# Front of the kernel: reordered input transposes, PSUM bank assignment for the modulation rows, filler matmuls, and a split of the first three projections into upper and lower passes

A Trainium2 kernel in raw Bass, reviewed for correctness before it was run.

## The reference

~~~python
import math
import jax, jax.numpy as jnp
from jax import lax
import numpy as np
D_MODEL = 1024
BATCH = 1
SEQ = 512
DEPTH = 1
HEAD_DIM = 64
SB_HEADS = 8
SB_WIDTH = SB_HEADS * HEAD_DIM
RW_HEADS = 8
RW_WIDTH = RW_HEADS * HEAD_DIM
DECAY_LORA = 64
ICLR_LORA = 64
GATE_LORA = 160
N_BRANCHES = 2
SHIFT_WIDTH = 3 * RW_WIDTH + DECAY_LORA + ICLR_LORA + GATE_LORA
IN_COLS = 3 * SB_WIDTH + SHIFT_WIDTH + N_BRANCHES * D_MODEL
N_GROUPS = 4
EXPERTS_PER_GROUP = 8
N_EXPERTS = N_GROUPS * EXPERTS_PER_GROUP
TOP_K_IN_GROUP = 2
D_EXPERT = 512
Q_BLOCK = 128
NORM_EPS = 1e-6
GN_EPS = 64e-5
L2_EPS = 1e-12
kernel_name = 'hybrid_stickbreak_rwkv7_hmoe_block'
def rmsnorm(x, g):
    xf = x.astype(jnp.float32)
    inv = lax.rsqrt(jnp.mean(xf * xf, axis=-1, keepdims=True) + NORM_EPS)
    return (xf * inv).astype(x.dtype) * g
def stick_breaking_attention(q, k, v):
    seq_len = q.shape[2]
    scale = 1.0 / math.sqrt(q.shape[-1])
    outs = []
    for i in range(seq_len // Q_BLOCK):
        q0 = i * Q_BLOCK
        n_keys = q0 + Q_BLOCK
        qb = q[:, :, q0:n_keys].astype(jnp.float32)
        kb = k[:, :, :n_keys].astype(jnp.float32)
        vb = v[:, :, :n_keys].astype(jnp.float32)
        z = jnp.einsum('bhqd,bhkd->bhqk', qb, kb) * scale
        t_idx = q0 + jnp.arange(Q_BLOCK)[:, None]
        s_idx = jnp.arange(n_keys)[None, :]
        strict = s_idx < t_idx
        log_keep = jnp.where(strict, jax.nn.log_sigmoid(-z), 0.0)
        later = lax.cumsum(log_keep, axis=3, reverse=True) - log_keep
        att = jnp.where(strict, jnp.exp(jax.nn.log_sigmoid(z) + later), 0.0)
        outs.append(jnp.einsum('bhqk,bhkd->bhqd', att, vb).astype(v.dtype))
    return jnp.concatenate(outs, axis=2)
def token_shift(p, mu):
    prev = jnp.pad(p[:, :-1], ((0, 0), (1, 0), (0, 0)))
    return p + mu * (prev - p)
def rwkv7_time_mix(cols, shift_mu, w0, w_decay_up, a0, w_iclr_up, w_gate_up, k_k, k_a, r_k, lnx_w, lnx_b):
    b, s, _ = cols.shape
    xs = token_shift(cols, shift_mu)
    r, k, v, wd, ad, gd = jnp.split(
        xs, [RW_WIDTH, 2 * RW_WIDTH, 3 * RW_WIDTH, 3 * RW_WIDTH + DECAY_LORA,
             3 * RW_WIDTH + DECAY_LORA + ICLR_LORA], axis=-1)
    w = -jax.nn.softplus(-(w0 + jnp.tanh(wd) @ w_decay_up)) - 0.5
    decay = jnp.exp(-jnp.exp(w.astype(jnp.float32)))
    a = jax.nn.sigmoid(a0 + ad @ w_iclr_up)
    g = jax.nn.sigmoid(gd) @ w_gate_up
    kk = k * k_k
    k = k * (1.0 + (a - 1.0) * k_a)
    def heads(t):
        return t.astype(jnp.float32).reshape(b, s, RW_HEADS, HEAD_DIM)
    r_h, k_h, v_h, a_h, kk_h, dec_h = heads(r), heads(k), heads(v), heads(a), heads(kk), heads(decay)
    kk_h = kk_h / jnp.maximum(jnp.sqrt(jnp.sum(kk_h * kk_h, axis=-1, keepdims=True)), L2_EPS)
    vec_a = -kk_h
    vec_b = kk_h * a_h
    def step(state, inp):
        r_t, dec_t, k_t, v_t, a_t, b_t = inp
        sa = jnp.einsum('bhvk,bhk->bhv', state, a_t)
        state = (state * dec_t[:, :, None, :] + sa[..., None] * b_t[:, :, None, :]
                 + v_t[..., None] * k_t[:, :, None, :])
        return state, jnp.einsum('bhvk,bhk->bhv', state, r_t)
    tm = lambda t: jnp.moveaxis(t, 1, 0)
    state0 = jnp.zeros((b, RW_HEADS, HEAD_DIM, HEAD_DIM), jnp.float32)
    _, y = lax.scan(step, state0, (tm(r_h), tm(dec_h), tm(k_h), tm(v_h), tm(vec_a), tm(vec_b)))
    y = jnp.moveaxis(y, 0, 1)
    mean = jnp.mean(y, axis=-1, keepdims=True)
    var = jnp.mean(jnp.square(y - mean), axis=-1, keepdims=True)
    yn = ((y - mean) * lax.rsqrt(var + GN_EPS)).reshape(b, s, RW_WIDTH)
    yn = yn * lnx_w.astype(jnp.float32) + lnx_b.astype(jnp.float32)
    bonus = jnp.sum(r_h * k_h * r_k.astype(jnp.float32), axis=-1, keepdims=True) * v_h
    out = (yn + bonus.reshape(b, s, RW_WIDTH)) * g.astype(jnp.float32)
    return out.astype(cols.dtype)
def hybrid_mixer(h, w_in, gate_bias, shift_mu, w0, w_decay_up, a0, w_iclr_up, w_gate_up,
                 k_k, k_a, r_k, lnx_w, lnx_b, w_o_sb, w_o_rw, w_out):
    b, s, _ = h.shape
    p = h @ w_in
    q, k, v, rw_cols, gate_logits = jnp.split(
        p, [SB_WIDTH, 2 * SB_WIDTH, 3 * SB_WIDTH, 3 * SB_WIDTH + SHIFT_WIDTH], axis=-1)
    to_bhsd = lambda t: t.reshape(b, s, SB_HEADS, HEAD_DIM).transpose(0, 2, 1, 3)
    y_sb = stick_breaking_attention(to_bhsd(q), to_bhsd(k), to_bhsd(v))
    y_sb = y_sb.transpose(0, 2, 1, 3).reshape(b, s, SB_WIDTH)
    y_rw = rwkv7_time_mix(rw_cols, shift_mu, w0, w_decay_up, a0, w_iclr_up, w_gate_up,
                          k_k, k_a, r_k, lnx_w, lnx_b)
    gates = jax.nn.sigmoid(gate_logits + gate_bias)
    g_sb, g_rw = jnp.split(gates, 2, axis=-1)
    merged = g_sb * (y_sb @ w_o_sb) + g_rw * (y_rw @ w_o_rw)
    return merged @ w_out
def hierarchical_moe(h, w_group, w_router, w_up1, w_up3, w_down):
    b, s, d = h.shape
    t = h.reshape(b * s, d)
    n = t.shape[0]
    group_logits = (t @ w_group).astype(jnp.float32)
    group_prob = jax.nn.softmax(group_logits, axis=-1)
    group_sel = jnp.argmax(group_logits, axis=-1)
    group_w = jnp.max(group_prob, axis=-1, keepdims=True)
    expert_logits = (t @ w_router).astype(jnp.float32).reshape(n, N_GROUPS, EXPERTS_PER_GROUP)
    in_group = jnp.einsum('nge,ng->ne', expert_logits, jax.nn.one_hot(group_sel, N_GROUPS, dtype=jnp.float32))
    top_p, top_i = lax.top_k(jax.nn.softmax(in_group, axis=-1), TOP_K_IN_GROUP)
    top_p = top_p / jnp.sum(top_p, axis=-1, keepdims=True)
    expert_ids = group_sel[:, None] * EXPERTS_PER_GROUP + top_i
    combine = jnp.sum(jax.nn.one_hot(expert_ids, N_EXPERTS, dtype=jnp.float32)
                      * (group_w * top_p)[..., None], axis=1).astype(t.dtype)
    y = jnp.zeros_like(t)
    for e in range(N_EXPERTS):
        hid = jax.nn.silu(t @ w_up1[e]) * (t @ w_up3[e])
        y = y + combine[:, e:e + 1] * (hid @ w_down[e])
    return y.reshape(b, s, d)
def setup_inputs(seed: int = 0) -> dict:
    key = jax.random.key(seed)
    ks = jax.random.split(key, 32)
    f32 = jnp.float32
    L = DEPTH
    def nrm(k, shape, scale):
        return jax.random.normal(k, shape, f32) * scale
    return {
        'x': nrm(ks[0], (BATCH, SEQ, D_MODEL), 1.0),
        'c': nrm(ks[1], (BATCH, D_MODEL), 1.0),
        'w_mod': nrm(ks[2], (L, D_MODEL, 6 * D_MODEL), 0.5 * D_MODEL ** -0.5),
        'b_mod': nrm(ks[3], (L, 6 * D_MODEL), 0.01),
        'norm_gains': 1.0 + nrm(ks[4], (L, 4, D_MODEL), 0.02),
        'w_in': nrm(ks[5], (L, D_MODEL, IN_COLS), D_MODEL ** -0.5),
        'gate_bias': nrm(ks[6], (L, N_BRANCHES * D_MODEL), 0.01),
        'shift_mu': jax.random.uniform(ks[7], (L, SHIFT_WIDTH), f32),
        'w0': nrm(ks[8], (L, RW_WIDTH), 0.5),
        'w_decay_up': nrm(ks[9], (L, DECAY_LORA, RW_WIDTH), 0.5 * DECAY_LORA ** -0.5),
        'a0': nrm(ks[10], (L, RW_WIDTH), 0.1),
        'w_iclr_up': nrm(ks[11], (L, ICLR_LORA, RW_WIDTH), ICLR_LORA ** -0.5),
        'w_gate_up': nrm(ks[12], (L, GATE_LORA, RW_WIDTH), GATE_LORA ** -0.5),
        'k_k': 0.85 + nrm(ks[13], (L, RW_WIDTH), 0.05),
        'k_a': 1.0 + nrm(ks[14], (L, RW_WIDTH), 0.05),
        'r_k': nrm(ks[15], (L, RW_HEADS, HEAD_DIM), 0.1),
        'lnx_w': 1.0 + nrm(ks[16], (L, RW_WIDTH), 0.02),
        'lnx_b': nrm(ks[17], (L, RW_WIDTH), 0.01),
        'w_o_sb': nrm(ks[18], (L, SB_WIDTH, D_MODEL), SB_WIDTH ** -0.5),
        'w_o_rw': nrm(ks[19], (L, RW_WIDTH, D_MODEL), RW_WIDTH ** -0.5),
        'w_out': nrm(ks[20], (L, D_MODEL, D_MODEL), D_MODEL ** -0.5),
        'w_group': nrm(ks[21], (L, D_MODEL, N_GROUPS), D_MODEL ** -0.5),
        'w_router': nrm(ks[22], (L, D_MODEL, N_EXPERTS), D_MODEL ** -0.5),
        'w_up1': nrm(ks[23], (L, N_EXPERTS, D_MODEL, D_EXPERT), D_MODEL ** -0.5),
        'w_up3': nrm(ks[24], (L, N_EXPERTS, D_MODEL, D_EXPERT), D_MODEL ** -0.5),
        'w_down': nrm(ks[25], (L, N_EXPERTS, D_EXPERT, D_MODEL), D_EXPERT ** -0.5),
    }
def reference(x, c, w_mod, b_mod, norm_gains, w_in, gate_bias, shift_mu, w0, w_decay_up, a0,
              w_iclr_up, w_gate_up, k_k, k_a, r_k, lnx_w, lnx_b, w_o_sb, w_o_rw, w_out,
              w_group, w_router, w_up1, w_up3, w_down):
    for l in range(DEPTH):
        mod = jax.nn.silu(c) @ w_mod[l] + b_mod[l]
        sh1, sc1, gt1, sh2, sc2, gt2 = [m[:, None, :] for m in jnp.split(mod, 6, axis=-1)]
        h = rmsnorm(x, norm_gains[l, 0]) * (1.0 + sc1) + sh1
        y = hybrid_mixer(h, w_in[l], gate_bias[l], shift_mu[l], w0[l], w_decay_up[l], a0[l],
                         w_iclr_up[l], w_gate_up[l], k_k[l], k_a[l], r_k[l], lnx_w[l], lnx_b[l],
                         w_o_sb[l], w_o_rw[l], w_out[l])
        x = x + gt1 * rmsnorm(y, norm_gains[l, 1])
        h = rmsnorm(x, norm_gains[l, 2]) * (1.0 + sc2) + sh2
        y = hierarchical_moe(h, w_group[l], w_router[l], w_up1[l], w_up3[l], w_down[l])
        x = x + gt2 * rmsnorm(y, norm_gains[l, 3])
    return x
_drawn_inputs = setup_inputs
def setup_inputs(seed=0):
    import zlib
    import numpy as np
    out = dict(_drawn_inputs(seed))
    spreads = {}
    factors = {'gate_bias': 7.372, 'k_k': 4.407, 'lnx_w': 3.122, 'lnx_b': 8.0}
    for name, (base, spread) in spreads.items():
        noise = np.random.default_rng([zlib.crc32(name.encode()), seed]).standard_normal(out[name].shape)
        drawn = base * np.exp(spread * noise) if base else spread * noise
        out[name] = __import__('jax').numpy.asarray(drawn.astype(out[name].dtype))
    for name, factor in factors.items():
        out[name] = (out[name] * factor).astype(out[name].dtype)
    return out
~~~

## The kernel before

This version passed the check below.

Parts that the change does not touch are left out, as marked.

~~~python
from contextlib import ExitStack
import numpy as np
import concourse.bass as bass
from concourse import mybir
F32 = mybir.dt.float32
F32R = mybir.dt.float32r
I32 = mybir.dt.int32
ALU = mybir.AluOpType
ACT = mybir.ActivationFunctionType
AX = mybir.AxisListType.X
P = 128
T = 512
D = 1024
KD = D // P
NT = T // P
W = 512
FT = W // P
HD = 64
NH = 8
C = 64
NCH = T // C
E = 32
EG = 8
NG = 4
CAP = 64
NSET = 3
LOOPED = 30
MAXO = 18
LAST = LOOPED + MAXO
MAXB = LAST + E - LOOPED
NOWHERE = 4096
DECAY = float(np.exp(-0.5))
BIG = 1e30
COL_Q, COL_K, COL_V = 0, W, 2 * W
COL_RW = 3 * W
COL_LORA = COL_RW + 3 * W
N_LORA = 288
COL_GATE = COL_LORA + N_LORA
OFF = [0, 512, 1024, 896]
WID = [T - P * j for j in range(NT)]
ZW = 1280
# ... lines 42 to 44 left out
CONST = {}
# ... lines 46 to 49 left out
NCONST = _at
NEARLY = CONST["ntri"][0]
_rows = [("mu", 15), ("w0", 4), ("a0", 4), ("kk", 4), ("ka", 4), ("rk", 4), ("lnw", 4), ("lnb", 4), ("gb", 16),
         ("bl", 32), ("gl", 24)]
NROW = sum(w for _, w in _rows)
_pw = _rows + [("c", 8), ("bmod", 16), ("g0", 8), ("silc", 8), ("omka", 4), ("A1", 8), ("SH1", 8), ("ss", 16), ("rs", 16),
               ("modc", 32)]
PAR = {}
# ... lines 58 to 61 left out
NPAR = _at
# ... lines 63 to 91 left out
def build(nc, x, c, w_mod, b_mod, gains, w_in, gate_bias, shift_mu, w0, w_decay_up, a0, w_iclr_up, w_gate_up,
# ... lines 93 to 95 left out
    with ctx:
        def sb(name, shape, dt=F32):
            return ctx.enter_context(nc.sbuf_tensor(name, shape, dt))
        def sem(name):
            return ctx.enter_context(nc.semaphore(name))
        h2_dram = nc.dram_tensor("h2_rows", [T, D], F32, kind="Internal").ap()
        mod_dram = nc.dram_tensor("late_rows", [4, D], F32, kind="Internal").ap()
# ... lines 103 to 105 left out
        with (nc.sbuf_tensor("results", [P, D], F32R) as yo, nc.sbuf_tensor("key_rows", [P, 2, T], F32) as key_rows,
              nc.sbuf_tensor("key_diagonals", [P, 2, NT, P], F32) as key_diag):
            pass
        with nc.sbuf_tensor("h2_tiles", [P, 2, D], F32) as h2tok:
            pass
        h_lo_first = sb("h_lower_first", [P, 6, T], F32R)
        with (nc.sbuf_tensor("w_upper", [P, 3, KD, P], F32R) as w_hi, nc.sbuf_tensor("h_lower_last", [P, 2, T], F32R) as h_lo_last,
              nc.sbuf_tensor("w_lower1", [P, 4096], F32R) as w_lo1, nc.sbuf_tensor("w_lower2", [P, 4096], F32R) as w_lo2,
              nc.sbuf_tensor("between0", [P, 6 * 2048], F32), nc.sbuf_tensor("wo1_lower", [P, KD, T], F32R) as wo1_lower,
              nc.sbuf_tensor("between1", [P, 7 * 2048], F32), nc.sbuf_tensor("h_upper", [P, KD, T], F32R) as h_hi):
            pass
        with nc.sbuf_tensor("m_lower", [P, KD, T], F32R) as m_lower:
            pass
        with (nc.sbuf_tensor("over0", [P, 4096], F32), nc.sbuf_tensor("wo0_lower", [P, KD, 512], F32R) as wo0_lower,
              nc.sbuf_tensor("over1", [P, 4096 + 1024], F32), nc.sbuf_tensor("m_upper0", [P, 2, 512], F32R) as m_upper0,
              nc.sbuf_tensor("beside_rows", [P, 2048], F32), nc.sbuf_tensor("m_upper2", [P, 4, 512], F32R) as m_upper2,
              nc.sbuf_tensor("over2", [P, 6 * 2048], F32), nc.sbuf_tensor("wo0_upper0", [P, 4, 512], F32R) as wo0_upper0,
              nc.sbuf_tensor("over3", [P, 2048], F32), nc.sbuf_tensor("wo0_upper1", [P, 4, 512], F32R) as wo0_upper1,
              nc.sbuf_tensor("over4", [P, 2048], F32), nc.sbuf_tensor("m_upper1", [P, 2, 512], F32R) as m_upper1,
              nc.sbuf_tensor("over5", [P, 3072], F32), nc.sbuf_tensor("wo1_upper", [P, KD, 512], F32R) as wo1_upper):
            pass
        with (nc.sbuf_tensor("on0", [P, 3 * 4096 + 2048], F32), nc.sbuf_tensor("orw_upper0", [P, 2, D], F32R) as orw_upper0,
              nc.sbuf_tensor("on1", [P, 6 * 2048], F32), nc.sbuf_tensor("orw_upper1", [P, 2, D], F32R) as orw_upper1,
              nc.sbuf_tensor("on2", [P, 2048], F32), nc.sbuf_tensor("y_lower", [P, FT, T], F32R) as y_lo,
              nc.sbuf_tensor("on3", [P, 3 * 2048], F32), nc.sbuf_tensor("orw_lower1", [P, 2, D], F32R) as orw_lower1):
            pass
        ring = sb("ring", [P, 3, 4096])
        with nc.sbuf_tensor("under_gates", [P, 2 * 2048], F32), nc.sbuf_tensor("gate_upper", [P, 2, KD, P], F32R) as gate_hi:
            pass
        with nc.sbuf_tensor("below", [P, 10 * 2048], F32), nc.sbuf_tensor("sp_parts", [P, 4, ZW], F32R) as sp_parts:
            pass
        with nc.sbuf_tensor("under_back", [P, 12 * 2048 + 512], F32), nc.sbuf_tensor("back", [P, NSET, T], F32R) as back:
# ... lines 138 to 142 left out
        PC = sb("PC", [P, FT * NCH])
        ST = sb("ST", [P, 2, FT * HD])
        SDZ = sb("SDZ", [P, 2, FT * HD])
# ... lines 146 to 152 left out
        ps = ctx.enter_context(nc.psum_tensor("ps", [P, 8, 512], F32))
# ... lines 154 to 177 left out
        AR = S(s_AR, 2).rearrange("p (f c a t) -> p f c a t", f=FT, c=NCH, a=2)
# ... lines 179 to 265 left out
        N_RW = len(proj_tiles)
        proj_tiles += [(name, P * f, P) for name in ("AQ", "AK") for f in range(FT)]
        N_UNITS = len(proj_tiles) + KD // 2
# ... lines 269 to 300 left out
        w_now_ready, back_step = sem("w_now_ready"), sem("back_step")
        back_done, back_added, yo_upper, x1_back = (sem(n) for n in (
            "back_done", "back_added", "yo_upper", "x1_back"))
        hg_done, hg_ready, up_done, sil_ready, hid_ready, ht_done, ht_ready, down_done, yo_ready = (sem(n) for n in (
            "hg_done", "hg_ready", "up_done", "sil_ready", "hid_ready", "ht_done", "ht_ready", "down_done", "yo_ready"))
        hrow_in = [sem(f"hrow_in{u}") for u in range(NSET)]
        UP_BANK, DOWN_BANK = 2, 3
        BACK_BANK, FIN_BANK = (4, 6, 4, 6), (4, 6, 0, 2)
        SUMMED_BY_PE = (0, 3)
        fin_ss, fin_sum, fin_row, fin_rstd, first_ready, fin_ready = (sem(n) for n in (
            "fin_ss", "fin_sum", "fin_row", "fin_rstd", "first_ready", "fin_ready"))
        out_stored = sem("out_stored")
        N_SMALL = 1
        FILL_ATT = 5
        X_BANK = (0, 1, 2, 3, 4, 3, 5, 6)
        LATE_BANK = (2, 3, 4, 5, 2, 3, 2, 3)
        GRAM_FILL = (1, 2)
        GR_PART = 6
        GN_BANK = (0, 1, 6, 7, 4, 5, 6, 7)
        HP_BANK = (0, 1, 6, 7)
        wv = w_in.rearrange("o (k p) n -> p (o k) n", k=KD)
        mv = w_mod.rearrange("o (p k) n -> p (o k) n", k=KD)
        def win(a, n):
            return wv[:, :, a:a + n], KD * n
        mod = [(mv[:, :, 512 * j:512 * j + 512], 4096) for j in range(12)]
        wo = w_out.rearrange("o (k p) n -> p (o k) n", p=P)
        gate_q = [win(COL_GATE + 256 * j, 256) for j in range(8)]
        gate_e = [win(COL_GATE + P * n, P) for n in range(KD)]
        EARLY = (0, 2, 1, 3)
        chunk_table = [("MOD0", *mod[0], 0), ("MOD2", *mod[2], 2), ("LORA", *win(COL_LORA, N_LORA), 1), ("MOD1", *mod[1], 5),
                       ("MOD3", *mod[3], 6), ("CK", *win(COL_RW + W, W), 2), ("MOD4", *mod[4], 6),
# ... lines 332 to 351 left out
        GATE_HALVES = 2 * KD
        N_GATED = N_UNITS + KD
        W_ROUNDED, W_SPLIT, H_SPLIT, H_ROUNDED = N_UNITS + GATE_HALVES, N_GATED + GATE_HALVES + FT, KD // 2 + FT, KD + 1 + FT
# ... lines 355 to 378 left out
        def unit(n):
# ... lines 380 to 383 left out
            return name, slice(0, KD), slice(a, a + w)
        def upper(n):
            if n >= len(proj_tiles):
                return w_hi[:, n % 3, :, :].rearrange("p k n -> p (k n)").rearrange("p (k n) -> p k n", k=2)
            return w_hi[:, n % 3, :, 0:proj_tiles[n][2]]
        def lower(n):
            name, ks, cols = unit(n)
            i = chunk_names.index(name)
# ... lines 392 to 528 left out
        def _(pool):
            for k in range(0, KD, 2):
                pool.wait_ge(h_rounded, k + 1)
                nc.gpsimd.tensor_tensor(h_lo[k], h_first[:, k, :], h_hi[:, k, :].bitcast(F32), ALU.subtract).then_inc(h_split[0], 1)
            def diag(buf, ready):
                for j in range(NT):
# ... lines 535 to 549 left out
            def gate_lower(i):
                hi, lo, whole_ = gate_half(i)
                pool.wait_ge(w_rounded, N_UNITS + i + 1)
                nc.gpsimd.tensor_tensor(lo, whole_, hi.bitcast(F32), ALU.subtract).then_inc(w_split, 1)
            pool.wait_ge(w_split, N_GATED + 2)
            for i in range(2, GATE_HALVES - 2):
                gate_lower(i)
            pool.wait_ge(orw_in, 32)
            pool.wait_ge(st_done, NCH - 1)
            for k in range(FT):
# ... lines 560 to 564 left out
                whole_k = orw[k // 2][:, k % 2, :]
                nc.gpsimd.tensor_copy(orw_hi[k], whole_k).then_inc(h_split[0], 1)
                pool.wait_ge(h_split[0], KD // 2 + k + 1)
                nc.gpsimd.tensor_tensor(orw_lo[k], whole_k, orw_hi[k].bitcast(F32), ALU.subtract).then_inc(w_split, 1)
            def output_weight_lower(half, k):
                pool.wait_ge(w_rounded, W_ROUNDED + KD * half + k + 1)
                nc.gpsimd.tensor_tensor(wo_lo[half][k], chunk(("WO1", "WO0")[half], KD)[:, k, :], wo_hi[half][k].bitcast(F32), ALU.subtract).then_inc(w_split, 1)
            for k in range(KD):
                output_weight_lower(0, k)
# ... lines 574 to 583 left out
            def gather_rows(u, index):
                nc.gpsimd.indirect_dma_start(
                    out=hrow[u], out_offset=None, in_=h2_dram.rearrange("t (j n) -> (t j) n", j=2),
                    in_offset=bass.IndirectOffsetOnAxis(ap=index, axis=0), bounds_check=2 * T - 1, oob_is_err=False).then_inc(hrow_in[u], 16)
            for u in range(1, NSET):
                gather_rows(u, idx_i[:, u:u + 1])
# ... lines 590 to 614 left out
        def _(act):
# ... lines 616 to 620 left out
            A = nc.scalar.activation
# ... lines 622 to 647 left out
            A(V("rs", 8, 4), V("ss", 0, 4), ACT.Exp, scale=-0.5).then_inc(rstd0, 1)
            act.wait_ge(mod_done, 1)
            def weight_upper(n):
                name, ks, cols = unit(n)
                arrived(act, name)
                if n >= 3:
                    act.wait_ge(w_used, n - 2)
                A(upper(n), chunk(name, KD)[:, ks, cols], ACT.Copy).then_inc(w_rounded, 1)
            weight_upper(0)
            weight_upper(1)
            for k in range(KD):
                if k == KD // 2:
                    weight_upper(2)
                act.wait_ge(modcol_ready, 1 + 2 * k // KD)
                if k % 2 == 0:
                    act.wait_ge(xT_done, k + 1)
                    A(h_first[:, k, :], ps[:, X_BANK[k], :], ACT.Identity, scale=V("A1", k), bias=V("SH1", k)).then_inc(xT_even, 1)
                    act.wait_ge(xT_even, k // 2 + 1)
                else:
                    act.wait_ge(xT_odd, k // 2 + 1)
                A(h_hi[:, k, :], h_first[:, k, :], ACT.Copy).then_inc(h_rounded, 1)
            g = 0
            def evac(dst, func, **kw):
                nonlocal g
                act.wait_ge(pa_done, g + 1)
                bank = ps[:, g % 6, 0:T]
                ins = A(dst, bank[0:dst.shape[0], :], func, **kw)
                ins.then_inc(pa_evac, 1)
                g += 1
                return ins
            for n in range(N_RW):
# ... lines 679 to 758 left out
            act.wait_ge(dve_chunk, 8)
            A(h_kept[:, :, :], h_lo_last[:, :, :].bitcast(F32), ACT.Copy).then_inc(h_rounded, 1)
            act.wait_ge(h_rounded, KD + 1)
            A(merged[:, 6:KD, :], gates_last[:, :, :], ACT.Sigmoid).then_inc(gs_ready, 1)
            def by_parity(a):
# ... lines 764 to 845 left out
            for f in range(FT):
                act.wait_ge(yrw_ready, f + 1)
                A(y_hi[f], S4(s_y)[:, f, :], ACT.Copy).then_inc(h_rounded, 1)
            gate_evac(6)
            gate_evac(7)
            nc.scalar.preload_act_table_set("natural_log_exp_and_others")
            def output_weight_upper(half, k):
                A(wo_hi[half][k], chunk(("WO1", "WO0")[half], KD)[:, k, :], ACT.Copy).then_inc(w_rounded, 1)
            arrived(act, "WO1")
            for k in range(KD):
                output_weight_upper(0, k)
                act.wait_ge(merged_ready, k + 1)
                A(m_hi[k], merged[:, k, :], ACT.Copy).then_inc(h_rounded, 1)
            arrived(act, "WO0")
            for k in range(KD):
# ... lines 861 to 900 left out
            nc.scalar.preload_act_table_set("silu_and_others")
            def expert_act(blocks, weight, loaded=None, final=False):
                act.wait_ge(up_done, blocks)
                A(sil, ps[:, UP_BANK, 0:256], ACT.Silu).then_inc(sil_ready, 1)
# ... lines 905 to 934 left out
        def _(dve):
            links = [0]
            def link(ins):
                links[0] += 1
                ins.then_inc(dve_link, 1)
                dve.wait_ge(dve_link, links[0])
            TT, TS, STT, CP = (nc.vector.tensor_tensor, nc.vector.tensor_scalar, nc.vector.scalar_tensor_tensor,
                               nc.vector.tensor_copy)
            nc.vector.memset(prow[:, :], 0.0).then_inc(prow_zero, 1)
            link(nc.vector.memset(silp[:, :, :], 0.0))
            nc.vector.memset(raw[:, :, 0:1], 0.0)
            dve.wait_ge(act_link, 1)
            TT(silp[:, :, 0:1], V("silc").rearrange("p (k o) -> p k o", o=1), V("c").rearrange("p (k o) -> p k o", o=1),
               ALU.mult).then_inc(silp_ready, 1)
            link(TT(V("silc"), V("silc"), V("c"), ALU.mult))
            def mod_rows_out(j):
                dve.wait_ge(mod_done, j + 1)
                row, half = EARLY[j] // 2, EARLY[j] % 2
                CP(acc_e[:, row, 512 * half:512 * half + 512], ps[:, 5 + j % 2, :]).then_inc(acc_ready, 1)
            def late_steps(j, ks):
                acc, src = acc_l[j], chunk(f"MOD{4 + j}", KD)
                if ks[0] == 0:
                    arrived(dve, f"MOD{4 + j}")
                for k in ks:
                    if k == 0:
                        ins = TS(acc, src[:, k, :], V("silc", 0), None, ALU.mult)
                    else:
                        ins = STT(acc, src[:, k, :], V("silc", k), acc, ALU.mult, ALU.add)
                    link(ins)
                if ks[-1] == KD - 1:
                    nc.vector.engine_nop().then_inc(dve_chunk, 1)
                    nc.vector.engine_nop().then_inc(lacc_ready, 1)
            def late_chunk(j):
                late_steps(j, range(KD))
            def weight_lower(n):
                name, ks, cols = unit(n)
                dve.wait_ge(w_rounded, n + 1)
                TT(lower(n), chunk(name, KD)[:, ks, cols], upper(n).bitcast(F32), ALU.subtract).then_inc(w_split, 1)
            dve.wait_ge(rstd0, 1)
            for t in range(NT):
                TS(xn[:, t, :], xin[:, t, :], V("rs", 8 + t), None, ALU.mult).then_inc(xn_ready, 1)
            mod_rows_out(0)
            dve.wait_ge(rows_turned, 1)
            CP(par[:, 0:NROW], ps[:, 7, P:P + NROW])
            CP(par[:, PAR["bmod"][0]:PAR["bmod"][0] + 3 * KD], ps[:, 7, 2 * P:2 * P + 3 * KD]).then_inc(par_ready, 1)
            mod_rows_out(1)
            dve.wait_ge(par_ready, 1)
            def modulation_columns(half):
                at = 4 * half
                dve.wait_ge(modcol_done, half + 1)
                TT(V("SH1", at, 4), ps[:, 7, at:at + 4], V("bmod", at, 4), ALU.add)
                link(TT(V("A1", at, 4), ps[:, 7, 8 + at:12 + at], V("bmod", 8 + at, 4), ALU.add))
                STT(V("A1", at, 4), V("A1", at, 4), 1.0, V("g0", at, 4), ALU.add, ALU.mult).then_inc(modcol_ready, 1)
            def odd_rows(half):
                dve.wait_ge(modcol_ready, half + 1)
                for k in (4 * half + 1, 4 * half + 3):
                    dve.wait_ge(xT_done, k + 1)
                    TS(h_first[:, k, :], ps[:, X_BANK[k], :], V("A1", k), V("SH1", k), ALU.mult, ALU.add).then_inc(xT_odd, 1)
                for k in (4 * half + 1, 4 * half + 3):
                    dve.wait_ge(h_rounded, k + 1)
                    TT(h_lo[k], h_first[:, k, :], h_hi[:, k, :].bitcast(F32), ALU.subtract).then_inc(h_split[1], 1)
            modulation_columns(0)
            weight_lower(0)
            odd_rows(0)
            weight_lower(1)
            mod_rows_out(2)
            weight_lower(2)
            mod_rows_out(3)
            modulation_columns(1)
            odd_rows(1)
            link(TS(V("omka"), V("ka"), -1.0, 1.0, ALU.mult, ALU.add))
            order = [(12, lora[:, 0, :], P), (13, lora[:, 1, :], P), (14, lora[0:32, 2, :], 32)]
            order += [(4 + f, S4(s_k)[:, f, :], P) for f in range(FT)]
            order += [(f, S4(s_r)[:, f, :], P) for f in range(FT)]
            order += [(8 + f, S4(s_v)[:, f, :], P) for f in range(FT)]
            for n, (m, dst, r_) in enumerate(order):
                dve.wait_ge(pa_evac, n + 1)
                if n == 3:
                    dve.wait_ge(xT_done, KD)
                b = raw[0:r_, n % 2, :]
                link(TT(dst, b[:, 0:T], b[:, 1:T + 1], ALU.subtract))
                STT(dst, dst, V("mu", m)[0:r_, :], b[:, 1:T + 1], ALU.mult, ALU.add).then_inc(shifted, 1)
                weight_lower(n + 3)
                if 2 <= n <= 12 and n % 3 != 1:
                    late_steps(n // 3 if n % 3 == 2 else n // 3 - 1, range(0, 4) if n % 3 == 2 else range(4, 8))
# ... lines 1020 to 1024 left out
            for f in range(FT):
                dve.wait_ge(pa_evac, 15 + f + 1)
                for cc in range(NCH):
                    sl = slice(C * cc, C * cc + C)
                    ins = nc.vector.tensor_tensor_scan(S4(s_cum)[:, f, sl], K("ones")[:, 0:C], S4(s_sig)[:, f, sl], 0.0,
                                                       ALU.mult, ALU.add)
            link(ins)
# ... lines 1032 to 1041 left out
            weight_lower(N_RW + 4)
            dve.wait_ge(pa_done, 15 + 3 * FT)
            ARv = S(s_AR, 2).rearrange("p (g a t) -> p g a t", a=2, t=C)
            P3 = lambda i: S(i).rearrange("p (g t) -> p g t", t=C)
# ... lines 1046 to 1070 left out
            for n in range(1, 3 * NCH, 2):
# ... lines 1072 to 1074 left out
                CP(dst[0:64, cc, :, :], src[:, :, 0:64])
                CP(dst[64:128, cc, :, :], src[:, :, 64:128]).then_inc(tr_dve, 1)
            def gate_split_early(n):
                up, low, whole_ = gate_parts_early(n)
                arrived(dve, f"GS{n}")
                link(CP(up, whole_))
                TT(low, whole_, up.bitcast(F32), ALU.subtract).then_inc(w_split, 1)
            dve.wait_ge(tr_done, 3 * NCH)
            gate_split_early(0)
# ... lines 1084 to 1099 left out
            for j in range(NH):
                dve.wait_ge(lcol_done, j + 1)
                TT(own[:, j % 4], ps[:, LATE_BANK[j], :].rearrange("p (q n) -> p q n", q=4),
                   K("ident").rearrange("p (o n) -> p o n", o=1).broadcast_to((P, 4, P)), ALU.mult).then_inc(lcol_evac, 1)
                dve.wait_ge(lcol_evac, j + 1)
                ins = nc.vector.tensor_reduce(modc[:, 4 * j:4 * j + 4].rearrange("p (q o) -> p q o", o=1), own[:, j % 4], AX, ALU.add)
# ... lines 1106 to 1121 left out
            for f in range(FT):
                BA = psf[:, 0:1024].rearrange("p (c a t) -> p c a t", c=NCH, a=2)
                KA = psf[:, 3072:4096].rearrange("p (c a t) -> p c a t", c=NCH, a=2)
                MM = ps[:, 4 + f % 2, :].rearrange("p (c t) -> p c t", c=NCH)
# ... lines 1126 to 1152 left out
            for i in range(2):
                hi, lo, whole_ = gate_half(i)
                dve.wait_ge(w_rounded, N_UNITS + i + 1)
                TT(lo, whole_, hi.bitcast(F32), ALU.subtract).then_inc(w_split, 1)
            PCv = PC[:, :].rearrange("p (f c) -> p f c", c=NCH)
            f4 = lambda a: a.rearrange("p (f v) -> p f v", f=FT)
            pairs = lambda a: a.rearrange("p (g b v) -> p g b v", b=2, v=HD)
            for cc in range(NCH):
                if cc == 0:
                    dve.wait_ge(hp_evac, 8)
                    CP(Zs[:, :], tok[s_H][:, 0, :, :].rearrange("p f v -> p (f v)")).then_inc(zc_evac, 1)
                else:
                    dve.wait_ge(zc_done, cc)
# ... lines 1166 to 1168 left out
                if cc < NCH - 1:
                    if cc == 0:
                        dve.wait_ge(st_done, 1)
                        CP(ST[:, 1, :], ps[:, 6, 0:256]).then_inc(st_evac, 1)
                    else:
                        dve.wait_ge(st_evac, cc)
# ... lines 1175 to 1188 left out
            for f in range(FT):
                dve.wait_ge(h_rounded, KD + 1 + f + 1)
                TT(y_lo[:, f, :], S4(s_y)[:, f, :], y_hi[f].bitcast(F32), ALU.subtract).then_inc(h_split[1], 1)
            def merged_lower(k):
                dve.wait_ge(h_rounded, H_ROUNDED + k + 1)
                TT(m_lo[k], merged[:, k, :], m_hi[k].bitcast(F32), ALU.subtract).then_inc(h_split[1], 1)
            dve.wait_ge(sb_gated, KD)
            for n in range(KD):
# ... lines 1197 to 1214 left out
            R = rview
# ... lines 1216 to 1256 left out
            dve.wait_ge(x1T_done, NT)
            CP(x1T[:, (NT - 1) % 2, 4:KD, :], ps[:, 3, :].rearrange("p (k t) -> p k t", k=4)).then_inc(x1T_evac, 1)
            dve.wait_ge(rstd2, NT)
            logits_out(2)
# ... lines 1261 to 1340 left out
            link(TT(routf[:, 4:8], routf[:, 0:4], rt[:, 36:40], ALU.mult))
            CP(slot_key, K("slot")[:, 0:NSET]).then_inc(back_step, 1)
            def add_back(t, sent):
                dve.wait_ge(back_done, sent)
                TT(two_banks(acc[:, t, :]), two_banks(acc[:, t, :]), ps[:, BACK_BANK[t]:BACK_BANK[t] + 2, :], ALU.add).then_inc(back_added, 1)
            def yo_lower(blocks, weight, final=False):
                dve.wait_ge(yo_upper, blocks)
                for a, h in ((0, 0), (HD, 512)):
# ... lines 1349 to 1356 left out
            def back_rows(u, turn):
# ... lines 1358 to 1363 left out
                if u == NSET - 1:
                    dve.wait_ge(back_step, turn_steps * turn + turn_steps)
                    TS(slot_key, slot_key, float(NSET * CAP), None, ALU.add).then_inc(back_step, 1)
            def expert_dve(before, rows, weight, first=False, last=False):
                if not first:
                    add_back(0, NT * before - 3)
# ... lines 1370 to 1373 left out
                dve.wait_ge(ht_done, before + 1)
                CP(hidT, ps[:, 1, 0:256]).then_inc(ht_ready, 1)
                if first:
                    dve.wait_ge(table_done, 3)
                    dve.wait_ge(h2_moved, 16 * NT)
                    CP(key_rows[:, :, :], ps[:, BACK_BANK[1]:BACK_BANK[1] + 2, :]).then_inc(back_added, 1)
                    dve.wait_ge(table_done, 4)
                    CP(w_slot, ps[:, BACK_BANK[0], 0:MAXB]).then_inc(table_ready, 1)
                    dve.wait_ge(table_ready, 2)
                if not last:
# ... lines 1384 to 1428 left out
            dve.wait_ge(fin_rstd, NT)
            dve.wait_ge(x1_back, 2)
            dve.wait_ge(fin_row, 2)
            for h in range(2):
                STT(acc[:, 3, 512 * h:512 * h + 512], ps[:, FIN_BANK[0] + h, :], V("rs", 12 + 3), x1_rows[3][:, 512 * h:512 * h + 512],
                    ALU.mult, ALU.add).then_inc(fin_ready, 1)
        @block.tensor
        def _(pe):
            mm, tr = nc.tensor.matmul, nc.tensor.transpose
            ident = K("ident")
            pe.wait_ge(consts_in, 16)
            def mod_rows(i):
                w = chunk(f"MOD{EARLY[i]}", KD)
                arrived(pe, f"MOD{EARLY[i]}")
                if i >= 2:
                    pe.wait_ge(acc_ready, i - 1)
                for k in range(KD):
                    q = 32 * (k % 4)
                    last = mm(ps[q:q + 32, 5 + i % 2, :], silp[:, k, :], w[:, k, :], start=(k < 4), stop=(k >= 4))
                last.then_inc(mod_done, 1)
            def mod_columns(i):
                pe.wait_ge(acc_ready, i + 1)
                row, half = EARLY[i] // 2, EARLY[i] % 2
                for k in range(4 * half, 4 * half + 4):
                    last = mm(ps[:, 7, KD * row + k:KD * row + k + 1], acc_e[:, row, P * k:P * k + P], K("ones")[:, 0:1],
                              start=True, stop=True, skip_group_check=True)
                return last
            def x_transpose_tile(k):
                for t in range(NT):
                    last = tr(ps[:, X_BANK[k], P * t:P * t + P], xn[:, t, P * k:P * k + P], ident)
                last.then_inc(xT_done, 1)
            pe.wait_ge(silp_ready, 1)
            mod_rows(0)
            pe.wait_ge(rows_in, 16 * 14)
            tr(ps[:, 7, P:P + NROW], prow[:, :], ident[0:NROW, 0:NROW])
            tr(ps[:, 7, 2 * P:2 * P + 3 * KD], erow, ident[0:3 * KD, 0:3 * KD]).then_inc(rows_turned, 1)
            pe.wait_ge(xn_ready, NT)
            for k in range(4):
                x_transpose_tile(k)
            mod_rows(1)
            pe.wait_ge(par_ready, 1)
            mod_columns(0)
            mod_columns(1).then_inc(modcol_done, 1)
            x_transpose_tile(4)
            g = 0
            def group():
                nonlocal g
                if g >= 6:
                    pe.wait_ge(pa_evac, g - 5)
                g += 1
                return (g - 1) % 6
            tile_bank = {}
            def project(n, ks=range(KD)):
                m_ = proj_tiles[n][2]
                if ks[0] == 0:
                    tile_bank[n] = group()
                    pe.wait_ge(w_split, n + 1)
                b = tile_bank[n]
                for k in ks:
                    if n == 0:
                        pe.wait_ge(h_rounded, k + 1)
                        pe.wait_ge(h_split[k % 2], k // 2 + 1)
                    hi, lo = upper(n)[:, k, :], lower(n)[:, k, :]
                    mm(ps[0:m_, b, :], hi, h_hi[:, k, :], start=(k == 0), stop=False)
                    used = mm(ps[0:m_, b, :], hi, h_lo[k], start=False, stop=False)
                    last = mm(ps[0:m_, b, :], lo, h_hi[:, k, :], start=False, stop=(k == KD - 1))
                if ks[-1] == KD - 1:
                    used.then_inc(w_used, 1)
                    last.then_inc(pa_done, 1)
            project(0, range(4))
            mod_rows(2)
            project(1, range(4))
            pe.wait_ge(xT_odd, 2)
            x_transpose_tile(5)
            mod_rows(3)
            project(2, range(2))
            mod_columns(2)
            mod_columns(3).then_inc(modcol_done, 1)
            project(2, range(2, 4))
            x_transpose_tile(6)
            x_transpose_tile(7)
            for n in range(3):
                project(n, range(4, KD))
            for n in range(3, N_RW):
                project(n)
            pe.wait_ge(lora_in, 16 * 5)
            pe.wait_ge(lora_tri, 1)
            pe.wait_ge(shifted, 3)
            for f in range(FT):
                mm(ps[:, group(), :], wlo[0:64, 0, P * f:P * f + P], lora[0:64, 0, :], start=True, stop=True).then_inc(pa_done, 1)
            for f in range(FT):
                mm(ps[:, group(), :], wlo[64:128, 0, P * f:P * f + P], lora[64:128, 0, :], start=True, stop=True).then_inc(pa_done, 1)
            for f in range(FT):
                b = group()
                mm(ps[:, b, :], wlo[:, 1, P * f:P * f + P], lora[:, 1, :], start=True, stop=False)
                mm(ps[:, b, :], wlo[0:32, 2, P * f:P * f + P], lora[0:32, 2, :], start=False, stop=True).then_inc(pa_done, 1)
            pe.wait_ge(kk2_ready, 1)
            for f in range(FT):
                if f == 2:
                    project(N_RW)
                if f >= 2:
                    pe.wait_ge(kk_max, f - 1)
                mm(ps[:, 6 + f % 2, :], K("blk"), S4(s_kk2)[:, f, :], start=True, stop=True).then_inc(pd_done, 1)
            for n in range(N_RW + 1, len(proj_tiles)):
                project(n)
            def bonus_sums():
                pe.wait_ge(bonus_in, 1)
                for f in range(FT):
                    if f >= 2:
                        pe.wait_ge(bonus_ready, f - 1)
                    mm(ps[:, 6 + f % 2, :], K("blk"), S4(s_bonus)[:, f, :], start=True, stop=True).then_inc(pd_done, 1)
            banks = [group() for _ in range(NT)]
            for n in range(len(proj_tiles), N_UNITS):
                pe.wait_ge(w_split, n + 1)
                for kk in range(2):
                    k = 2 * (n - len(proj_tiles)) + kk
                    hi, lo = upper(n)[:, kk, :], lower(n)[:, kk, :]
                    for t in range(NT):
                        at, b = slice(P * t, P * t + P), banks[t]
                        mm(ps[:, b, :], h_hi[:, k, at], hi, start=(k == 0), stop=False)
                        used = mm(ps[:, b, :], h_lo[k][:, at], hi, start=False, stop=False)
                        last = mm(ps[:, b, :], h_hi[:, k, at], lo, start=False, stop=(k == KD - 1))
                        if k == KD - 1:
                            last.then_inc(pa_done, 1)
                used.then_inc(w_used, 1)
                if n == len(proj_tiles) + 1:
                    bonus_sums()
# ... lines 1556 to 1587 left out
            def values(p):
# ... lines 1589 to 1596 left out
                last.then_inc(av_all, 2)
            def gate(branch, n, ks, bank):
                if ks[0] == 0:
                    if branch == "GS":
                        pe.wait_ge(w_split, N_UNITS + n + 1)
                    else:
                        arrived(pe, f"{branch}{n // 2}")
# ... lines 1604 to 1609 left out
                if branch == "GR":
                    for k in ks:
                        i = 2 * n + k // 4
                        if k % 4 == 0:
                            pe.wait_ge(w_split, gate_split(i))
                        if n == 0 and k == 6:
                            pe.wait_ge(h_rounded, KD + 1)
                        hi, lo, _whole = gate_half(i)
                        mm(ps[:, bank, :], hi[:, k % 4, :], h_hi[:, k, :], start=(k == 0), stop=False)
# ... lines 1619 to 1628 left out
                if ks[-1] == KD - 1:
                    last.then_inc(mix_done, 1)
            def attention_output(n, ks):
                if ks[0] == 0:
                    arrived(pe, "OSB")
# ... lines 1634 to 1654 left out
            def late_sum(j):
                if j >= 4:
                    earlier = max(i for i in range(j) if LATE_BANK[i] == LATE_BANK[j])
                    pe.wait_ge(lcol_evac, earlier + 1)
                mm(ps[:, LATE_BANK[j], :], K("ones"), acc_l[j], start=True, stop=True).then_inc(lcol_done, 1)
            for j in range(6):
                late_sum(j)
# ... lines 1662 to 1812 left out
            for f in range(KD):
# ... lines 1814 to 1817 left out
                for k in range(FT):
                    if f == 0:
                        pe.wait_ge(h_split[1], KD // 2 + k + 1)
                        pe.wait_ge(w_split, orw_split(k))
                    at = slice(P * f, P * f + P)
                    mm(ps[:, f % 4, :], orw_hi[k][:, at], y_hi[k], start=(k == 0), stop=False)
# ... lines 1824 to 1826 left out
            def transposes_x1(t):
                if t:
                    pe.wait_ge(x1T_evac, t)
                for half in (1, 0):
                    pe.wait_ge(x1_ready, 2 * t + 2 - half)
                    for k in range(4 * half, 4 * half + 4):
                        last = tr(psf[:, 1024 * (t % 2) + P * k:1024 * (t % 2) + P * k + P], x1[:, t, P * k:P * k + P], ident)
                    if t == NT - 1 or half == 0:
                        last.then_inc(x1T_done, 1)
            def router_logits(t):
# ... lines 1837 to 1840 left out
                last.then_inc(logit_done, 1)
            def output_products(half, t, k):
                if t == 0:
                    pe.wait_ge(h_split[1], H_SPLIT + k + 1)
                    pe.wait_ge(w_split, W_SPLIT + KD * half + k + 1)
                at, bank = slice(P * t, P * t + P), 4 * half + t
                mm(ps[:, bank, :], m_hi[k][:, at], wo_hi[half][k], start=(k == 0), stop=False)
# ... lines 1848 to 1969 left out
            turned(0)
            def expert(u, turn, before, last=False):
                expert_up(u, turn, before)
                if before is None:
# ... lines 1974 to 2006 left out
_INS = ['x', 'c', 'w_mod', 'b_mod', 'norm_gains', 'w_in', 'gate_bias', 'shift_mu', 'w0', 'w_decay_up', 'a0',
        'w_iclr_up', 'w_gate_up', 'k_k', 'k_a', 'r_k', 'lnx_w', 'lnx_b', 'w_o_sb', 'w_o_rw', 'w_out',
        'w_group', 'w_router', 'w_up1', 'w_up3', 'w_down']
def kernel(**inputs):
# ... lines 2011 to 2014 left out
    for name in _INS:
        a = np.ascontiguousarray(inputs[name])
        arrays[f"in_{name}"] = a
        args.append(nc.dram_tensor(f"in_{name}", a.shape, mybir.dt.from_np(a.dtype), kind="ExternalInput").ap())
    arrays["in_consts"] = constants()
    args.append(nc.dram_tensor("in_consts", (P, NCONST), F32, kind="ExternalInput").ap())
    args.append(nc.dram_tensor("out_0", (1, T, D), F32, kind="ExternalOutput").ap())
# ... lines 2022 to 2025 left out
~~~

## The change

The change keeps the tensor engine busy while the normalised, modulated input is being built. Input tile 6 is transposed earlier, into bank 5, so modulation rows 1 to 3 now all use bank 6, and `X_TURN` records the new transpose order for the consumers. Eight small matmuls fill the wait for the first modulated tiles. The first half of projection 0 and the second halves of the first three projections then run the products that need only the rounded `h_hi`, except `lower[7]·h_hi[7]`, before the products with `h_lo`, which arrive later.

~~~diff
--- before.py
+++ after.py
@@ -312,8 +312,10 @@
         out_stored = sem("out_stored")
         N_SMALL = 1
         FILL_ATT = 5
         X_BANK = (0, 1, 2, 3, 4, 3, 5, 6)
+        X_TURN = (0, 1, 2, 3, 4, 6, 5, 7)
+        ROWS_BANK = (5, 6, 6, 6)
         LATE_BANK = (2, 3, 4, 5, 2, 3, 2, 3)
         GRAM_FILL = (1, 2)
         GR_PART = 6
         GN_BANK = (0, 1, 6, 7, 4, 5, 6, 7)
@@ -659,9 +661,9 @@
                 if k == KD // 2:
                     weight_upper(2)
                 act.wait_ge(modcol_ready, 1 + 2 * k // KD)
                 if k % 2 == 0:
-                    act.wait_ge(xT_done, k + 1)
+                    act.wait_ge(xT_done, X_TURN[k] + 1)
                     A(h_first[:, k, :], ps[:, X_BANK[k], :], ACT.Identity, scale=V("A1", k), bias=V("SH1", k)).then_inc(xT_even, 1)
                     act.wait_ge(xT_even, k // 2 + 1)
                 else:
                     act.wait_ge(xT_odd, k // 2 + 1)
@@ -949,9 +951,9 @@
             link(TT(V("silc"), V("silc"), V("c"), ALU.mult))
             def mod_rows_out(j):
                 dve.wait_ge(mod_done, j + 1)
                 row, half = EARLY[j] // 2, EARLY[j] % 2
-                CP(acc_e[:, row, 512 * half:512 * half + 512], ps[:, 5 + j % 2, :]).then_inc(acc_ready, 1)
+                CP(acc_e[:, row, 512 * half:512 * half + 512], ps[:, ROWS_BANK[j], :]).then_inc(acc_ready, 1)
             def late_steps(j, ks):
                 acc, src = acc_l[j], chunk(f"MOD{4 + j}", KD)
                 if ks[0] == 0:
                     arrived(dve, f"MOD{4 + j}")
@@ -987,15 +989,15 @@
                 STT(V("A1", at, 4), V("A1", at, 4), 1.0, V("g0", at, 4), ALU.add, ALU.mult).then_inc(modcol_ready, 1)
             def odd_rows(half):
                 dve.wait_ge(modcol_ready, half + 1)
                 for k in (4 * half + 1, 4 * half + 3):
-                    dve.wait_ge(xT_done, k + 1)
+                    dve.wait_ge(xT_done, X_TURN[k] + 1)
                     TS(h_first[:, k, :], ps[:, X_BANK[k], :], V("A1", k), V("SH1", k), ALU.mult, ALU.add).then_inc(xT_odd, 1)
                 for k in (4 * half + 1, 4 * half + 3):
                     dve.wait_ge(h_rounded, k + 1)
                     TT(h_lo[k], h_first[:, k, :], h_hi[:, k, :].bitcast(F32), ALU.subtract).then_inc(h_split[1], 1)
+            weight_lower(0)
             modulation_columns(0)
-            weight_lower(0)
             odd_rows(0)
             weight_lower(1)
             mod_rows_out(2)
             weight_lower(2)
@@ -1440,12 +1442,12 @@
             def mod_rows(i):
                 w = chunk(f"MOD{EARLY[i]}", KD)
                 arrived(pe, f"MOD{EARLY[i]}")
                 if i >= 2:
-                    pe.wait_ge(acc_ready, i - 1)
+                    pe.wait_ge(acc_ready, i)
                 for k in range(KD):
                     q = 32 * (k % 4)
-                    last = mm(ps[q:q + 32, 5 + i % 2, :], silp[:, k, :], w[:, k, :], start=(k < 4), stop=(k >= 4))
+                    last = mm(ps[q:q + 32, ROWS_BANK[i], :], silp[:, k, :], w[:, k, :], start=(k < 4), stop=(k >= 4))
                 last.then_inc(mod_done, 1)
             def mod_columns(i):
                 pe.wait_ge(acc_ready, i + 1)
                 row, half = EARLY[i] // 2, EARLY[i] % 2
@@ -1469,8 +1471,11 @@
             pe.wait_ge(par_ready, 1)
             mod_columns(0)
             mod_columns(1).then_inc(modcol_done, 1)
             x_transpose_tile(4)
+            x_transpose_tile(6)
+            for _ in range(8):
+                mm(ps[:, 7, 3 * P:4 * P], ident, K("ones")[:, 0:P], start=True, stop=True, skip_group_check=True)
             g = 0
             def group():
                 nonlocal g
                 if g >= 6:
@@ -1484,32 +1489,54 @@
                     tile_bank[n] = group()
                     pe.wait_ge(w_split, n + 1)
                 b = tile_bank[n]
                 for k in ks:
-                    if n == 0:
-                        pe.wait_ge(h_rounded, k + 1)
-                        pe.wait_ge(h_split[k % 2], k // 2 + 1)
                     hi, lo = upper(n)[:, k, :], lower(n)[:, k, :]
                     mm(ps[0:m_, b, :], hi, h_hi[:, k, :], start=(k == 0), stop=False)
                     used = mm(ps[0:m_, b, :], hi, h_lo[k], start=False, stop=False)
                     last = mm(ps[0:m_, b, :], lo, h_hi[:, k, :], start=False, stop=(k == KD - 1))
                 if ks[-1] == KD - 1:
                     used.then_inc(w_used, 1)
                     last.then_inc(pa_done, 1)
-            project(0, range(4))
+            def project_h_upper(n, ks):
+                m_ = proj_tiles[n][2]
+                if ks[0] == 0:
+                    tile_bank[n] = group()
+                    pe.wait_ge(w_split, n + 1)
+                b = tile_bank[n]
+                for k in ks:
+                    if n == 0:
+                        pe.wait_ge(h_rounded, k + 1)
+                    mm(ps[0:m_, b, :], upper(n)[:, k, :], h_hi[:, k, :], start=(k == 0), stop=False)
+                    if k < KD - 1:
+                        mm(ps[0:m_, b, :], lower(n)[:, k, :], h_hi[:, k, :], start=False, stop=False)
+            def project_h_lower(n, ks):
+                m_, b = proj_tiles[n][2], tile_bank[n]
+                for k in ks:
+                    if n == 0:
+                        pe.wait_ge(h_split[k % 2], k // 2 + 1)
+                    used = mm(ps[0:m_, b, :], upper(n)[:, k, :], h_lo[k], start=False, stop=False)
+                if ks[-1] == KD - 1:
+                    used.then_inc(w_used, 1)
+                    mm(ps[0:m_, b, :], lower(n)[:, KD - 1, :], h_hi[:, KD - 1, :], start=False, stop=True).then_inc(pa_done, 1)
+            project_h_upper(0, range(2))
             mod_rows(2)
+            project_h_upper(0, range(2, 4))
+            project_h_lower(0, range(4))
             project(1, range(4))
             pe.wait_ge(xT_odd, 2)
             x_transpose_tile(5)
             mod_rows(3)
             project(2, range(2))
             mod_columns(2)
             mod_columns(3).then_inc(modcol_done, 1)
             project(2, range(2, 4))
-            x_transpose_tile(6)
             x_transpose_tile(7)
+            for ks in (range(4, 6), range(6, KD)):
+                for n in range(3):
+                    project_h_upper(n, ks)
             for n in range(3):
-                project(n, range(4, KD))
+                project_h_lower(n, range(4, KD))
             for n in range(3, N_RW):
                 project(n)
             pe.wait_ge(lora_in, 16 * 5)
             pe.wait_ge(lora_tri, 1)
~~~

## The check

The check is the build for the chip, then a run in the instruction-level simulator with its race detector on. The run must end, and the outputs must be finite and agree with the reference within bounds. The ways it can end:

A. it passes
B. a data race: two accesses to the same memory (SBUF, PSUM or DRAM) that nothing orders, a PSUM bank conflict among them
C. a semaphore race: a wait that different increments can meet, or an increment or clear that is not ordered with a wait and can change what the wait sees
D. deadlock or hang: instructions wait on each other for ever, whether the build finds the cycle, the simulator stops, or the run times out
E. NaN or inf turns up in an output or on the way
F. wrong values: finite, but they differ from the reference by more than the check allows
G. a read of memory that was never written or still holds another tile's data, or an access out of bounds
H. the build refuses the kernel: no space, an operand or instruction that the hardware rules do not allow, or a check of the builder such as low-precision accumulation
I. the chip stops the program with an error

## The review, before the run

**Transpose order.** The PE now issues tiles 0,1,2,3,4,6,5,7. `X_TURN = (0, 1, 2, 3, 4, 6, 5, 7)` gives `xT_done` thresholds of 6 for tile 6, 7 for tile 5 and 8 for tile 7. These match the issue order. The visible `xT_done, KD` wait still means all eight.

**Banks 5 and 6.**
- Tile 6 overwrites bank 5 after `mod_columns(0)` has waited `acc_ready` >= 1, so `mod_rows_out(0)` has read it.
- `mod_rows(2)` writes bank 6 after `acc_ready` >= 2, and `mod_rows(3)` after >= 3. Each follows the copy-out of the previous row.
- Tile 7 enters bank 6 after `mod_columns(3)` waited `acc_ready` >= 4.
- Tile 5 enters bank 3 after `xT_odd` >= 2.
- Projections 3, 4 and 5 reuse banks 3, 4 and 5 after `project_h_upper(0, ...)` has waited `h_rounded` up to 8. This covers the reads of tiles 5, 4 and 6.

**Projection split.**
- Bank 0 opens with `start=(k == 0)`, and each product occurs once. `lower[7]·h_hi[7]` is held back to carry `stop=True` and `pa_done`.
- Tile 0 waits `h_rounded` k+1 and `h_split[k % 2]` k//2+1. Tiles 1 and 2 use each k only after tile 0 has waited for it.
- `w_used` still fires after the last read of `upper(n)`, in order 0,1,2. Only the order of the fp32 sums changes.

**Deadlock.**
- `weight_lower(0)` now precedes `modulation_columns(0)`. It needs `w_rounded` 1, which ACT gives after LORA arrives and `mod_done` 1, neither of which depends on the modulation columns.
- `mod_rows(3)` needs `mod_rows_out(2)`, which follows `odd_rows(0)` and `weight_lower(1)`. Those need `h_rounded` 4 and `w_rounded` 2, and both are reachable.
- ACT reaches `weight_upper(2)` before it waits for `modcol_ready` 2. No cycle was found.

**Bank 7, the least trusted place.** `mod_columns(1).then_inc(modcol_done, 1)` releases the DVE. `modulation_columns(0)` then reads `ps[:, 7, at:at + 4]` and `ps[:, 7, 8 + at:12 + at]`.

On the PE, `x_transpose_tile(4)` and `x_transpose_tile(6)` follow with no wait. Then come eight times `mm(ps[:, 7, 3 * P:4 * P], ident, K("ones")[:, 0:P], ...)`. These write bank 7 on all 128 partitions.

Nothing on the PE waits for `modcol_ready` or any later DVE increment before those writes. The next wait is inside `project_h_upper`, after the fillers. Its `w_split` 1 would not help either, because `weight_lower(0)` now precedes the bank-7 reads on the DVE.

The columns are disjoint (0 to 15 against 384 to 511). The Trainium skill's page "PSUM — Partial Sum Buffer" says that this is not enough: a TensorE write and a VectorE access in one bank and quadrant collide whatever the columns, and must be ordered by semaphore.

The older code respects this. `pe.wait_ge(par_ready, 1)` before `mod_columns(0)` protects nothing but bank 7, since `mod_columns` uses no parameter and its columns differ from those being copied out. The later `mod_columns(2)` is ordered after the DVE reads through `acc_ready` 3.

Eight transposes stand between the release and the first filler, so the two may not overlap in a typical run. However, `weight_lower(0)`, about 1.2 µs of DVE work plus a wait for LORA and ACT, now sits before the reads and can delay them. An order-based detector reports the pair regardless of timing. A purely time-based one might miss it.

**Other points.** The fillers read constants only. Their `start=True` clears flags in bank 7, not data, and no accumulation is open there. Shapes are valid: 128 by 128 in a quarter bank.

A 0.25, B 0.66, C 0.01, D 0.03, E 0.01, F 0.01, G 0.01, H 0.01, I 0.01

Forecast: B

## The result

The version failed with a data race.

~~~text
PsumBankConflict: PSUM bank conflict (core 0): DVE READ(ps) and the earlier PE WRITE(ps) both use PSUM bank 7, partitions 0-31, and nothing orders them: the earlier instruction is PE instruction #56 and engine DVE is only synchronized with PE instructions through #42. Two engines may not access one 2048-byte PSUM bank within the same 32-partition quadrant at the same time, reads included and whether or not their bytes overlap (here partitions 0-127 on PE and 0-127 on DVE): the bank is one single-ported RAM per partition and the hardware does not arbitrate. On trn2 the NEFF runs to completion and NRT reports TRAINIUM_NC_ERROR_TYPE_PSUM_COLLISION (NRT_EXEC_COMPLETED_WITH_ERR, code 1004), a colliding read can return corrupted data and a colliding Activation or DVE write is mostly dropped; measured for every pairing of a PE write, an Activation read or write and a DVE read or write in one block, clean across quadrants and across banks. Order the two with a semaphore wait, or put them on different banks. (neuron-cc's scheduler fences such pairs, in a pass concourse does not run; Tile serializes the accesses to each PSUM bank.)
Prior Instruction I-3083 :  PE Matmult out=[dt.float32@ps_set+3968:[[4096, 128], [1, 128]]] in=[dt.float32@cst_set+128:[[1835, 128], [1, 128]], dt.float32@cst_set:[[1835, 128], [1, 128]]] start_tensor_calc=True stop_tensor_calc=True tile_size=(128, 128) tile_position=(0, 0) 
Current Instruction I-1643 : DVE TensorTensor wait:S[modcol_done]>=1 out=[dt.float32@par_set+167:[[239, 128], [1, 4]]] in=[dt.float32@ps_set+3584:[[4096, 128], [1, 4]], dt.float32@par_set+123:[[239, 128], [1, 4]]] op=AluOpType.add 
~~~

## The repair

A later version passed the same check. Against the failing version:

~~~diff
--- before.py
+++ after.py
@@ -1468,19 +1468,19 @@
             for k in range(4):
                 x_transpose_tile(k)
             mod_rows(1)
             pe.wait_ge(par_ready, 1)
             mod_columns(0)
             mod_columns(1).then_inc(modcol_done, 1)
             x_transpose_tile(4)
             x_transpose_tile(6)
             for _ in range(8):
-                mm(ps[:, 7, 3 * P:4 * P], ident, K("ones")[:, 0:P], start=True, stop=True, skip_group_check=True)
+                mm(ps[:, ROWS_BANK[2], 0:P], ident, K("ones")[:, 0:P], start=True, stop=True, skip_group_check=True)
             g = 0
             def group():
                 nonlocal g
                 if g >= 6:
                     pe.wait_ge(pa_evac, g - 5)
                 g += 1
                 return (g - 1) % 6
             tile_bank = {}
             def project(n, ks=range(KD)):
~~~

## Why

The fault is the bank that the eight filler products write: `mm(ps[:, 7, 3 * P:4 * P], ident, K("ones")[:, 0:P], start=True, stop=True, skip_group_check=True)`. Bank 7 still holds the modulation columns that the DVE has yet to read.

**Order on the PE.** `mod_columns(1).then_inc(modcol_done, 1)` releases the DVE. The lines `x_transpose_tile(4)`, `x_transpose_tile(6)` and the filler loop follow, with no wait between them. The last PE wait on DVE progress is `pe.wait_ge(acc_ready, i + 1)` inside `mod_columns(1)`. It covers only the copy of modulation row 1 and what the DVE did before that.

**Order on the DVE.** After `weight_lower(0)`, `modulation_columns(0)` waits `modcol_done` >= 1. It then reads `ps[:, 7, at:at + 4]` and `ps[:, 7, 8 + at:12 + at]` with `at` = 0. That wait orders the reads after the `mod_columns` products. Nothing orders them against the fillers.

**The numbers in the message.**
- Offset 3968 is 7 * 512 + 384, which is bank 7 from column 3 * P. Offset 3584 is bank 7, column 0. The DVE instruction waits `modcol_done` and adds, so it is the `SH1` line.
- Count the PE instructions from 1, leaving out waits. `mod_rows(0)` ends at 8, the two row transposes at 10, four x tiles at 26, `mod_rows(1)` at 34, `mod_columns(0)` at 38 and `mod_columns(1)` at 42. Hence "only synchronized with PE instructions through #42".
- The two x tiles take 43 to 50 and the fillers 51 to 58. Instruction #56 is therefore the sixth filler.

The columns are disjoint (0 to 3 against 384 to 511). The conflict is over the bank and the quadrant, not over bytes.

Before the change, the PE wrote banks 4, 0, 5 and others after that release. It first came back to bank 7 in `mod_columns(2)`. That call waits `acc_ready` 3, and `mod_rows_out(2)` gives the third increment after `modulation_columns(0)` in DVE order.

**The repair.** One line changes: the target becomes `ps[:, ROWS_BANK[2], 0:P]`, which is bank 6.
- The previous reader of bank 6 is `mod_rows_out(1)`, and `mod_columns(1)` has already waited `acc_ready` 2 for it.
- The next user is `mod_rows(2)`, on the same engine and later in program order. Its products with `start=(k < 4)` overwrite all 512 columns in each quadrant, so the filler values vanish.
- The next DVE read of bank 6 waits `mod_done` 3.
- Tile 6 sits in bank 5, so the fillers do not touch it.

This cures the race, because every pair on bank 6 that involves the fillers is ordered. It does not merely hide it from the check.

The `X_TURN` thresholds, the other `ROWS_BANK` uses, the split of `project` and the earlier `weight_lower(0)` all stay in the version that passed. None of them needed to change. A `modcol_ready` wait on the PE before the fillers would also order the pair, but it would put the wait back in front of work meant to fill it (not run).

The evidence does not settle whether the sixth filler and the DVE read overlapped in time. It also does not settle whether the old place of `weight_lower(0)` would have put the reads before the fillers in the simulation. They would have been unordered there too.

## On a chip

Yes, if the two accesses overlap in time: the Trainium skill's page "PSUM — Partial Sum Buffer" reports that a TensorE write and a VectorE read in one bank and quadrant, disjoint columns included, raise the collision error (status 1004) and that colliding reads mostly return wrong data. Here the words at risk are the shift and scale columns behind `SH1` and `A1`, for tiles 0 to 3, and so that half of the modulated input. Whether they overlap on a chip was not run.

## The review in hindsight

The review named the cause and the right letter. The deciding step was to ask what the PE waits for between `modcol_done` and the fillers: "Nothing on the PE waits for `modcol_ready` or any later DVE increment before those writes." It then refused to accept disjoint columns as safety and took the bank and quadrant as the unit of conflict.

Two supporting steps also held. It saw that the `w_split` wait comes after the fillers and would not help, since `weight_lower(0)` now runs before the bank 7 reads. It also read `pe.wait_ge(par_ready, 1)` as an existing guard of bank 7.

The message confirms both instructions. The parts it passed as safe (`X_TURN`, banks 5 and 6, the projection split, the deadlock trace) are unchanged in the version that passed, except that the fillers now also write bank 6.

## What to carry to other kernels

Dummy work added to keep an engine busy still writes somewhere, so give its target the same check as a real result: last reader, next writer, and the wait that orders each. In PSUM make that check per bank and 32-partition quadrant, because unused columns of a bank that another engine is about to read are not free space. For a candidate bank, check that its last reader on another engine has already been waited for, that no accumulation is open in it, and that its next user is ordered after the dummy write and overwrites what it left.
